# A change to a kernel

A Trainium2 kernel in raw Bass. Each change is traced through the code before it is run; then its result is given, and at the end why.

## The inputs

From the reference program:

~~~python
D_MODEL = 1024
BATCH = 1
SEQ = 1024
DEPTH = 2
DEC_BATCH = 8
DEC_SEQ = 8
PAST_LEN = 1024
PAGE_SIZE = 128
HEAD_DIM = 64
BLK = 128
DILATED = ((128, 1), (512, 4), (2048, 16))
N_DIL = len(DILATED)
H_A = D_MODEL // (2 * HEAD_DIM)
D_A = H_A * HEAD_DIM
QKV_A = N_DIL * 3 * D_A
D_B = D_MODEL // 2
GROUP_CH = 16
G_B = D_B // GROUP_CH
N_STATE = 64
H_C = D_MODEL // HEAD_DIM
KV_C = H_C // 4
WIN_C = 128
D_FF = 4 * D_MODEL
D_PLE = 256
N_AB = (DEPTH + 1) // 2
N_C = DEPTH // 2
RMS_EPS = 1e-6
NEG_INF = -1e30
kernel_name = 'hybrid_dilated_s5_sinkswa_decoder_step'
~~~

The reference program's inputs, by name, type and shape:

~~~text
x_prompt: float32 [1, 1024, 1024]
x_sample: float32 [8, 8, 1024]
cache_a1_kv: float32 [1, 8, 2, 128, 8, 64]
cache_a2_kv: float32 [1, 8, 2, 512, 8, 64]
cache_a3_kv: float32 [1, 8, 2, 1024, 8, 64]
state_b_re: float32 [1, 8, 32, 64]
state_b_im: float32 [1, 8, 32, 64]
cache_c_kv: float32 [1, 8, 2, 128, 4, 64]
p_prompt: float32 [2, 1, 1024, 256]
p_sample: float32 [2, 8, 8, 256]
w_in_ab: float32 [1, 1024, 5120]
w_out_ab: float32 [1, 1024, 1024]
ssm_a_re: float32 [1, 32, 64]
ssm_a_im: float32 [1, 32, 64]
ssm_log_dt: float32 [1, 32]
ssm_b_re: float32 [1, 32, 64, 16]
ssm_b_im: float32 [1, 32, 64, 16]
ssm_c_re: float32 [1, 32, 16, 64]
ssm_c_im: float32 [1, 32, 16, 64]
ssm_d: float32 [1, 512]
w_glu: float32 [1, 512, 512]
b_glu: float32 [1, 512]
w_in_c: float32 [1, 1024, 1536]
sinks_c: float32 [1, 16]
w_out_c: float32 [1, 1024, 1024]
g_pre_mix: float32 [2, 1024]
g_post_mix: float32 [2, 1024]
g_pre_ffn: float32 [2, 1024]
g_post_ffn: float32 [2, 1024]
g_ple: float32 [2, 1024]
w_ff1: float32 [2, 1024, 4096]
w_ff2: float32 [2, 4096, 1024]
w_ple: float32 [2, 256, 1024]
w_ple_gate: float32 [2, 1024, 1024]
~~~

## The kernel

This version passes the check below. Parts that the changes do not touch are left out, as marked.

~~~python
from contextlib import ExitStack, contextmanager
import concourse.bass as bass
from concourse import mybir
from concourse.alu_op_type import AluOpType as ALU
F32 = mybir.dt.float32
F32R = mybir.dt.float32r
ACT = mybir.ActivationFunctionType
AX = mybir.AxisListType.X
P = 128
D_MODEL = 1024
KC = D_MODEL // P
HEAD_DIM = 64
N_STATE = 64
H_A = 8
H_C = 16
NB, NS = 8, 8
SAMPLE = NB * NS
SEQ = 1024
T = SAMPLE + SEQ + 4
CH = T // 3
PADS = SAMPLE + SEQ
DILATION = (1, 4, 16)
ROWS = (128, 512, 1024)
SEEN = (128, 512, 512)
ROWS_C = 128
ST = 16
# ... lines 27 to 29 left out
ROW = 528
# ... lines 31 to 33 left out
L_BLK, N_BLK = 8, SEQ // 8
S5_COLS = N_BLK + NB + 1
W_U, W_QKV, W_GLU, W_OUT = 0, 2, 20, (21, 69)
W_FF, W_PLE, W_GATE = (25, 73), (57, 105), (59, 107)
W_QC, W_KC, W_VC, N_SLOTS = 63, 67, 68, 111
C_GLU, C_D, C_SINK, C_SINKROW, C_EPS, C_ONE, N_PARAM = 80, 84, 88, 104, 105, 106, 107
V_ARE, V_AIM, V_DT, V_X, V_R, V_TH, V_K, V_COS, V_SIN, V_ABR, V_ABI, V_CR, V_CI, V_T1, V_T2, V_T3 = range(16)
V_POW = 16
N_VEC = V_POW + 20
UNITS = ([4] * 2 + ([4] * 2 + [2] * 4) * 3 + [4] + [2] * 4 + [2] + [2, 8] * 15 + [8] + [0, 8] + [2] * 4
         + [2] * 5 + [4] + [2] * 4 + [2] + [2, 8] * 15 + [8] + [0, 8] + [2] * 4)
# ... lines 45 to 51 stand in the diff
        self.sem, self.base, self.extra = sem, 0, 0
    @property
    def at(self):
        return self.base + self.extra
    def add(self, n=1):
        self.extra += n
        return self.at
@contextmanager
def turns(eng, n, per):
    start = {c: c.at for c in per}
    with eng.Fori(0, n) as i:
        for c, k in per.items():
            c.base, c.extra = start[c] + i * k, 0
        yield i
    for c, k in per.items():
        assert c.extra == k, (c.sem, c.extra, k)
        c.base, c.extra = start[c] + n * k, 0
def build(nc, a):
    x_keep = nc.dram_tensor("x_keep", (P, KC, T), F32).ap()
    og = nc.dram_tensor("og", (3, SEQ, ROW), F32).ap()
    qk_keep = nc.dram_tensor("qk_keep", (P, 3, 8, SAMPLE), F32).ap()
    v_keep = nc.dram_tensor("v_keep", (SAMPLE, 3, 512), F32).ap()
    v_turn = nc.dram_tensor("v_turn", (SEQ, 512), F32).ap()
    u_turn = nc.dram_tensor("u_turn", (SAMPLE + SEQ, 512), F32).ap()
    s5_ca = nc.dram_tensor("s5_ca", (P, 2 * ST * 9 * 16), F32).ap()
# ... lines 77 to 82 stand in the diff
            made = []
            for stage in stages:
                with ExitStack() as s:
                    for n, c, dt in stage:
                        made.append(s.enter_context(nc.sbuf_tensor(n, [P, c], dt)))
                    assert sum(c for _, c, _ in stage) <= cols, (name, stage)
            whole = ctx.enter_context(nc.sbuf_tensor(name, [P, cols], F32))
            return whole, *made
        def sb(name, cols, dt=F32):
            return ctx.enter_context(nc.sbuf_tensor(name, [P, cols], dt))
        def sem(name):
            return ctx.enter_context(nc.semaphore(name))
        w_raw = sb("w_raw", SLOT)
        w_hi = [sb(f"w_hi{i}", SLOT, F32R) for i in range(2)]
        w_lo = [sb(f"w_lo{i}", SLOT, F32R) for i in range(2)]
        ident, mean, mask, param = sb("ident", P), sb("mean", P), sb("mask", 3 * P), sb("param", N_PARAM)
# ... lines 99 to 118 stand in the diff
            [("gate_hi", KC * T, F32R)],
            [("xd", KC * T, F32)],
# ... lines 121 to 147 stand in the diff
        full, free = sem("full"), (sem("free0"), sem("free1"))
        const_in = sem("const_in")
        x_half, x_in, x_out, x_made = sem("x_half"), sem("x_in"), sem("x_out"), sem("x_made")
        sq_made, sq_used, sums_read, inv_made = sem("sq_made"), sem("sq_used"), sem("sums_read"), sem("inv_made")
        tail_mm, tail_sq, tail_out, sig_made, kc_used, rst_mm = (
            sem(n) for n in ("tail_mm", "tail_sq", "tail_out", "sig_made", "kc_used", "rst_mm"))
        part_made, part_added, whole_sum = sem("part_made"), sem("part_added"), sem("whole_sum")
        scaled, hi_act, lo_made = sem("scaled"), sem("hi_act"), sem("lo_made")
# ... lines 156 to 158 left out
        turned, zeroed = sem("turned"), sem("zeroed")
        ss_max, vec_arg = sem("ss_max"), sem("vec_arg")
        out_done, kept, v_out, v_turned = sem("out_done"), sem("kept"), sem("v_out"), sem("v_turned")
        sx_in, kv_used, mask_in = sem("sx_in"), sem("kv_used"), sem("mask_in")
        k_in, v_in = (sem("k_in0"), sem("k_in1")), (sem("v_in0"), sem("v_in1"))
        qb_made, ss_mm, ss_masked, ss_exp, ss_norm = (sem(n) for n in ("qb_made", "ss_mm", "ss_masked", "ss_exp", "ss_norm"))
        st_mm, st_taken, spv_mm, spv_taken = (sem(n) for n in ("st_mm", "st_taken", "spv_mm", "spv_taken"))
        ssm_in, vec_act, u_out, ca_made, bt_made, bt_mm, b_evict, k_mm, k_evict, k_made, t_made, ca_parked, b_parked, k_parked, t_parked = (
            sem(n) for n in ("ssm_in", "vec_act", "u_out", "ca_made", "bt_made", "bt_mm", "b_evict", "k_mm", "k_evict",
                             "k_made", "t_made", "ca_parked", "b_parked", "k_parked", "t_parked"))
        kz_in, ub_in, bm_in, ubs_in, t_in, h0_in, d_in, ca_in, ys_out, ys_in = (
            sem(n) for n in ("kz_in", "ub_in", "bm_in", "ubs_in", "t_in", "h0_in", "d_in", "ca_in", "ys_out", "ys_in"))
# ... lines 171 to 177 stand in the diff
        XA, XD, TMP = tiles(xa, KC), tiles(xd, KC), tiles(tmp, 2)
        HH, HL = tiles(h_hi, KC), tiles(h_lo, KC)
        GH, XDL, PLE = tiles(gate_hi, KC), tiles(xd_late, KC), tiles(ple, KC)
        SQ, SQ2 = tiles(tmp, 6), tiles(sq2, 2)
        rs2, sq7 = sq2[:, 0:T], sq2[:, T:2 * T]
        HIDH, HIDL = [tiles(t, 2) for t in hid_hi], [tiles(t, 2) for t in hid_lo]
        ZB, ZH, ZL = tiles(zb_, 4), tiles(z_hi, 4), tiles(z_lo, 4)
        CAE, CA = (t[:, :].rearrange("p (c j k n) -> p c j k n", c=2, j=ST, k=9) for t in (ca_e, ca))
        BT = bt[:, :].rearrange("p (c j k) -> p c j k", c=2, j=ST)
        KP = bt[:, :].rearrange("p (j h k) -> p j h k", j=ST, h=2)
        BB = bb[:, :].rearrange("p (c j n) -> p c j n", c=2, j=ST)
        TE, TT = (t[:, :].rearrange("p (c j b) -> p c j b", c=2, j=ST) for t in (t_e, t_tab))
# ... lines 190 to 215 left out
        def over_tiles(eng, g, per_tile, tile):
# ... lines 217 to 224 left out
            else:
# ... lines 226 to 229 left out
                first = 2 - g // 2
# ... lines 231 to 257 left out
        def _(sp):
# ... lines 259 to 316 left out
            for g in range(3):
                first = W_QKV + 6 * g
# ... lines 319 to 388 left out
            used, smm, masked = Count(kv_used), Count(ss_mm), Count(ss_masked)
            load_values(1, 1)
            def next_keys(z):
                for b in range(2):
                    sp.wait_ge(ss_mm, smm.add())
                    load_keys(z * 2 + b, b)
                sp.wait_ge(ss_masked, masked.add())
                load_mask(z)
            def next_values(z):
# ... lines 398 to 408 stand in the diff
            sp.wait_ge(kz_in, 16)
            for k in range(L_BLK):
                src = u_turn[SAMPLE:SAMPLE + SEQ, :].rearrange("(b s) c -> s b c", s=L_BLK)[L_BLK - 1 - k]
                sp.dma_start(UB[:, k, :], src).then_inc(ub_in, 16)
            sp.dma_start(b_mat[:, :], s5_b).then_inc(bm_in, 16)
            sp.wait_ge(kv_used, 8)
            sp.wait_ge(ss_norm, 4)
            sp.wait_ge(spv_taken, 4)
            for k in range(L_BLK):
                src = u_turn[0:SAMPLE, :].rearrange("(n s) c -> s n c", s=NS)[NS - 1 - k]
                sp.dma_start(UBS[0:NB, k, :], src).then_inc(ubs_in, 16)
            sp.dma_start(t_tab[:, :], s5_t).then_inc(t_in, 16)
            sp.dma_start(h0[:, :], a["h0"]).then_inc(h0_in, 16)
            for k in range(L_BLK):
                sp.dma_start(DM[16 * k:16 * k + 16, :, :], s5_k[:, :, 16 * k:16 * k + P]).then_inc(d_in, 16)
            sp.dma_start(ca[:, :], s5_ca).then_inc(ca_in, 16)
            sp.wait_ge(ys_taken, 8)
            sp.dma_start(ys_turn, ubs[0:NB, :]).then_inc(ys_out, 16)
            sp.wait_ge(ys_out, 16)
            sp.dma_start(ys[0:SAMPLE, :], ys_turn.rearrange("n (s c) -> (n s) c", s=NS)).then_inc(ys_in, 16)
# ... lines 429 to 449 stand in the diff
                    sp.wait_ge(x_out, xout.at)
                    sp.dma_start(XD, x_keep).then_inc(x_in, 16)
# ... lines 452 to 456 left out
                def copy_batch(n, layer=layer):
                    s = bass.ds(n, 1)
                    for g in ((2,) if layer == 0 else (0, 1)):
                        r = ROWS[g]
                        src = a["kt"][g].rearrange("n p (j r) -> n p j r", j=4)
# ... lines 462 to 511 left out
        def _(pool):
            raw, hi, done = Count(raw_in), Count(hi_made), Count(slot_done)
# ... lines 514 to 528 left out
        def _(pe):
# ... lines 530 to 533 left out
            def late(sem_, value):
                if not (isinstance(value, int) and value <= 0):
                    pe.wait_ge(sem_, value)
# ... lines 537 to 560 left out
            def part_of_unit(slot, m, kc, c, XH, XL):
                WH, WL = halves(slot, KC)
# ... lines 563 to 602 left out
            def features(slot, XH, XL, kcs=KC, n_units=2, done=1, arriving=False, after={}, kcs_used=False):
                WH, WL = halves(slot, kcs)
                for m in range(n_units):
                    cols = slice(m * P, m * P + P)
                    s = m % 2
                    late(free[s], u.free[s].at)
                    u.free[s].add()
                    for kc in range(kcs):
                        if arriving and m == 0:
                            pe.wait_ge(lo_made, lo.add())
                        for w, x in ((WH, XH), (WL, XH), (WH, XL)):
                            first, last = kc == 0 and w is WH and x is XH, kc == kcs - 1 and x is XL
                            for c in range(3):
                                mm = pe.matmul(UNIT[s][:, c, :], w[:, kc, cols], x[:, kc, c * CH:(c + 1) * CH],
                                               start=first, stop=last)
                        if kcs_used and m == n_units - 1 and kc < kcs - 1:
                            mm.then_inc(kc_used, 1)
                    if m == n_units - 1:
                        mm.then_inc(slot_done, done)
                        u.done.add(done)
                    else:
                        mm.then_inc(full, 1)
                        u.full.add()
                    if m in after:
                        after[m]()
            def values(slot, XT=HH, XT_LO=HL, arriving=False):
                WH, WL = halves(slot, KC)
                for n, tt in enumerate(((0, 1, 2), (3, 4, 5), (6, 7), (8,))):
# ... lines 631 to 634 left out
                    def part_of(c, kc):
                        XH, XL = tokens[c](XT), tokens[c](XT_LO)
# ... lines 637 to 742 left out
            for g in range(3):
# ... lines 744 to 746 left out
                if g == 0:
# ... lines 748 to 757 left out
                    for r in range(4):
                        if r:
                            pe.wait_ge(k_evict, 2 * r)
                        for k in range(4):
                            for c in range(2):
                                for h in range(2):
                                    rows = slice(64 * h, 64 * h + 64)
# ... lines 765 to 767 left out
                slot_pairs(2, W_QKV + 6 * g + 2, HH, HL)
                u.all_free(pe)
                if g:
                    pe.wait_ge(v_turned, (0, 32, 48)[g])
                attend(g, H_A, XA[:, 4:8, :], V)
# ... lines 773 to 799 stand in the diff
                for n in range(9):
                    o = 0 if n == 0 else 320 + (n - 1) * P
                    out = psum[:, 4 + n // 4, (n % 4) * P:(n % 4 + 1) * P] if n < 8 else psum[:, 3, 384:512]
                    pe.transpose(out, s_sb[:, o:o + P], ident[:, :])
                for g in range(3):
                    mm = pe.transpose(psum[0:64, 3, g * P:g * P + P], s_sb[:, P + 64 * g:P + 64 * g + 64], ident[:, :])
                mm.then_inc(st_mm, 1)
                pe.wait_ge(st_taken, stt_.at)
            def pair_outputs():
                pe.wait_ge(spv_taken, spt_.add() - 1)
# ... lines 810 to 825 stand in the diff
            pair_turned()
            pair_outputs()
            pe.wait_ge(spv_taken, 4)
            pe.wait_ge(ub_in, 16 * L_BLK)
# ... lines 830 to 851 left out
            def block_outputs(r, bank, rows_out, cols, states):
                for k in range(4):
# ... lines 854 to 857 left out
                    for c in range(2):
                        for h in range(2):
                            rows = slice(64 * h, 64 * h + 64)
# ... lines 861 to 872 left out
            for z in range(2):
# ... lines 874 to 885 left out
                for r in (2 * z, 2 * z + 1):
                    pe.wait_ge(y_taken, 2 * (r + 1))
                    for k in range(L_BLK):
                        mm = pe.transpose(psum[:, 2 * r + k // 4, (k % 4) * P:(k % 4 + 1) * P], YT[:, k, r * P:(r + 1) * P], ident[:, :])
# ... lines 890 to 908 stand in the diff
                    def first_sums():
                        for c in range(3):
                            mean_square(c, False)
                    features(W_QC, HL, HH, arriving=True, after={0: first_sums})
# ... lines 913 to 915 left out
                    for t in range(9):
                        first = 0 if t == 8 else SAMPLE + t * P
# ... lines 918 to 984 left out
                features(W_PLE[layer] + 1, PH, PL, kcs=2, n_units=8, done=2,
                         after={1: two_chunks, 2: lambda: mean_square(2, False)})
# ... lines 987 to 993 left out
        def _(act):
            u, squ, lo, scl, tails, rd = Units(), Count(sq_used), Count(lo_made), Count(scaled), Count(tail_mm), Count(sums_read)
            xm, own = Count(x_made), Count(act_own)
            n_s, n_max, n_ptx, n_pt, n_pv, n_o, n_sc = (Count(s) for s in (s_mm, max_made, pt_mm, pt_mm, pv_mm, o_made, w_dif))
            n_turn, n_out = Count(turned), Count(o_out)
            def late(sem_, value):
                if not (isinstance(value, int) and value <= 0):
                    act.wait_ge(sem_, value)
# ... lines 1002 to 1019 left out
            def high(dst, src, ready, n):
                act.wait_ge(ready, n)
                act.activation(dst, src, ACT.Copy).then_inc(hi_act, 1)
# ... lines 1023 to 1122 left out
            for g in range(3):
# ... lines 1124 to 1130 left out
                if g == 0:
                    for r in range(8):
                        act.wait_ge(bt_mm, r + 1)
                        act.activation(bm_e[:, 512 * r:512 * r + 512], psum[:, 6 + r % 2, :], ACT.Copy).then_inc(b_evict, 1)
# ... lines 1135 to 1137 left out
                u.all_free(act)
                if g == 0:
                    act.wait_ge(zeroed, 1)
# ... lines 1141 to 1155 stand in the diff
            act.wait_ge(ut_mm, 9)
            act.activation(UT[:, :, N_BLK:], psum[:, 4, 0:32 * NB].rearrange("p (g b) -> p g b", g=32), ACT.Copy).then_inc(ut_act, 1)
# ... lines 1158 to 1170 left out
            for z in range(2):
# ... lines 1172 to 1181 left out
                for r in (2 * z, 2 * z + 1):
                    act.wait_ge(turn_mm, r + 2)
                    act.activation(ZB[:, r, SAMPLE:PADS].rearrange("p (b s) -> p s b", s=L_BLK),
                                   psum[:, 2 * r:2 * r + 2, :].rearrange("p n (s b) -> p (n s) b", b=N_BLK), ACT.Gelu_apprx_tanh).then_inc(act_own, 1)
                    own.add()
            act.wait_ge(zeroed, 3)
            for m in range(4):
# ... lines 1189 to 1212 stand in the diff
                    act.activation(rst[:, :], psum[:, 6, 0:72].rearrange("p (t k) -> p t k", k=8)[:, :, 0], ACT.Copy).then_inc(act_own, 1)
                    act.wait_ge(act_own, own.add())
                    u.skip(2, 2, 2, 2, 2)
                    for n, tt in enumerate(((0, 1, 2), (3, 4, 5), (6, 7), (8,))):
                        rows = slice(0, SAMPLE) if n == 3 else slice(0, P)
# ... lines 1218 to 1247 left out
                def tail_taken(c):
                    kc, cols = cut(c * KC)
# ... lines 1250 to 1266 left out
                def high_of(X, kind, i):
                    kc, cols = cut(i)
                    act.wait_ge(x_made, xm.add())
                    act.activation(X[:, kc, cols], XA[:, kc, cols], ACT.Copy, scale=G[:, layer, kind, kc:kc + 1]).then_inc(hi_act, 1)
                def square_of(i):
                    kc, cols = cut(i)
# ... lines 1273 to 1354 left out
        def _(dve):
# ... lines 1356 to 1360 left out
            def step(ins):
                ins.then_inc(dve_own, 1)
                dve.wait_ge(dve_own, own.add())
            def late(sem_, value):
                if not (isinstance(value, int) and value <= 0):
                    dve.wait_ge(sem_, value)
            def copy(dst, src):
                return dve.tensor_scalar(dst, src, 1.0, None, ALU.mult)
            def low(dst, src, high_):
                dve.wait_ge(hi_act, hi.add())
                dve.tensor_tensor(dst, src, high_.bitcast(F32), ALU.subtract).then_inc(lo_made, 1)
                lo.add()
# ... lines 1373 to 1505 left out
            def tt(out, x, y, op):
                step(dve.tensor_tensor(out, x, y, op))
# ... lines 1508 to 1617 left out
            for r in range(4):
                dve.wait_ge(k_mm, r + 1)
                for h in range(2):
                    ins = dve.tensor_copy(KP[0:16, 4 * r:4 * r + 4, h, :], psum[0:16, 6 + h, :].rearrange("p (k n) -> p k n", k=4))
# ... lines 1622 to 1631 left out
            for k in range(7):
                n = 1 << k
                ins = powers(n, k + 3, TE[:, 0, :, 0:n], TE[:, 1, :, 0:n], TE[:, 0, :, n:2 * n], TE[:, 1, :, n:2 * n], X3)
                if k < 6:
                    step(ins)
                else:
                    ins.then_inc(t_made, 1)
            dve.wait_ge(t_parked, 16)
            dve.memset(QST, 0.0).then_inc(zeroed, 1)
            u.skip(4, 4)
# ... lines 1642 to 1659 stand in the diff
            def pair_softmax():
                dve.wait_ge(ss_mm, ssm_.at)
                dve.wait_ge(mask_in, mi.add(16))
                late(st_mm, stt_.at)
                stt_.add()
                dve.tensor_tensor(s_sb[:, 0:320], psum[:, 0, 0:320], sm_sb[:, 0:320], ALU.add)
                dve.tensor_tensor(s_sb[:, 320:SK].rearrange("p (b c) -> p b c", b=2), psum[:, 1:3, :],
                                  sm_sb[:, 320:SK].rearrange("p (b c) -> p b c", b=2), ALU.add).then_inc(ss_masked, 1)
                dve.wait_ge(ss_masked, smk.add())
                dve.tensor_reduce(sstat[:, 0:1], s_sb[:, :], AX, ALU.max, negate=True).then_inc(ss_max, 1)
                dve.wait_ge(ss_exp, sse.add())
# ... lines 1671 to 1692 stand in the diff
            dve.memset(HV[:, :, :, 0:1], 0.0).then_inc(zeroed, 1)
            R1, R2, R3, R4 = (rx[:, 1024 * k:1024 * k + 1024].rearrange("p (j b) -> p j b", j=8) for k in range(4))
            dve.wait_ge(t_in, 16)
            for z in range(2):
                js = slice(8 * z, 8 * z + 8)
# ... lines 1698 to 1706 left out
                for j in range(8):
                    r = s5k[:, 8 * z + j:8 * z + j + 1].broadcast_to([P, N_BLK])
                    dve.tensor_tensor_scan(R1[:, j, :], r, R3[:, j, :], 0.0, ALU.mult, ALU.add)
                    ins = dve.tensor_tensor_scan(R2[:, j, :], r, R4[:, j, :], 0.0, ALU.mult, ALU.add)
# ... lines 1711 to 1727 left out
            tt(SX[2], SX[2], SX[3], ALU.add)
            dve.tensor_tensor(STS[:, 0], HV[:, 0, :, N_BLK + 1:], SX[0], ALU.add)
            dve.tensor_tensor(STS[:, 1], HV[:, 1, :, N_BLK + 1:], SX[2], ALU.add)
            dve.tensor_copy(st_o[:, 0:2 * ST].rearrange("p (c j) -> p c j", c=2), HV[:, :, :, N_BLK]).then_inc(state_out, 1)
            dve.wait_ge(turn_mm, 1)
# ... lines 1733 to 1774 stand in the diff
                    for c in range(3):
                        inverse()
                    for m in range(8):
                        u.wait(dve, m % 2 == 1)
                        dve.tensor_tensor(chunked(XA[:, m, :]), UNIT[m % 2], chunked(rs[:, :]), ALU.mult).then_inc(free[m % 2], 1)
# ... lines 1780 to 1794 left out
                    for j in range(2):
                        for o in range(2):
                            for par in range(2):
                                src = XA[64 * par:64 * par + 64, 4 * j + 2 * o:4 * j + 2 * o + 2, 0:SAMPLE]
                                h = 8 * j + 4 * o + par
                                out = QS[64 * o:64 * o + 64, :, j, h:h + 3:2, :]
                                ins = dve.tensor_scalar(out.rearrange("p n y q -> p y n q"), src.rearrange("p y (n q) -> p y n q", n=NB),
# ... lines 1802 to 1807 left out
                    step(dve.tensor_tensor(S, psum[:, 0:4, 0:2 * SKC], tiles(cm_sb, 4), ALU.add))
                    step(dve.tensor_reduce(cstat[:, 0:8], tiles(cs_s, NB), AX, ALU.max, negate=True))
                    dve.tensor_scalar(cstat[:, 0:8], cstat[:, 0:8], nsink[:, 16:17], None, ALU.min).then_inc(ss_max, 1)
                    dve.wait_ge(ss_exp, 5)
                    step(dve.tensor_tensor(cstat[:, 8:16], cstat[:, 8:16], cstat[:, 16:24], ALU.add))
                    step(dve.reciprocal(cstat[:, 24:32], cstat[:, 8:16]))
                    S8 = tiles(cs_s, NB)
                    dve.tensor_tensor(S8, S8, cstat[:, 24:32].unsqueeze(2).broadcast_to([P, NB, SKC]), ALU.mult).then_inc(ss_norm, 1)
                    dve.wait_ge(spv_mm, 1)
                    OC = tiles(ocs, 8)
                    O = psum[:, 0:2, :].rearrange("p b (n c) -> p (b n) c", n=4)
                    for j in range(2):
                        for o in range(2):
                            for par in range(2):
                                src = O[64 * o:64 * o + 64, :, j * 64 + o * 32 + par * 8:j * 64 + o * 32 + 32]
                                for y in range(2):
                                    ins = dve.tensor_copy(
# ... lines 1825 to 1897 left out
def _layouts(i):
# ... lines 1899 to 1950 left out
    params[:, C_GLU:C_GLU + 4] = f("b_glu")[0].reshape(4, P).T
    params[:, C_D:C_D + 4] = f("ssm_d")[0].reshape(4, P).T
    params[:, C_SINK:C_SINK + 16] = f("sinks_c")[0][None, :]
    params[:, C_SINKROW] = np.repeat(f("sinks_c")[0], NS)
# ... lines 1955 to 1961 stand in the diff
        new = [(t // NS == 2 * z + b) & (t % NS <= s) & ((s - t % NS) % d == 0) for d in DILATION]
        r1, r4 = np.arange(128)[None, :], np.arange(512)[None, :]
        smask[z] = np.concatenate([r1 >= s, *new, (r4 >= s) & ((r4 - s) % 4 == 0), (np.arange(512)[None, :] // 64 == s)], 1)
    out["smask"] = np.where(smask, 0, -1e30).astype(np.float32)
    sc_ = np.tile(np.arange(NS), H_C)[:, None]
# ... lines 1967 to 1972 left out
    h0 = [states(f(k)[0].transpose(1, 2, 0)) for k in ("state_b_re", "state_b_im")]
# ... lines 1974 to 1980 left out
    def keys(c):
# ... lines 1982 to 2038 left out
~~~

## The check

Each version is built for the chip and then run in the instruction-level simulator with its race detector on. The run must end, and the outputs must be finite and agree with the reference within bounds. A version can fail by a data race, a semaphore race, a deadlock, NaN or inf, wrong values, a read of memory that it has not written, or a refusal by the build. The simulator fills memory that was never written with NaN and refuses most reads of bytes that still belong to an earlier tile.

## Change 1, to the kernel above

~~~diff
--- before.py
+++ after.py
@@ -45,7 +45,7 @@
 assert len(UNITS) == N_SLOTS
 UNITS_AT = [sum(UNITS[:s]) for s in range(N_SLOTS + 1)]
 LO_GLU = 8 + 4 + 4
-LO_MIXED_A = LO_GLU + 9
+LO_MIXED_A = LO_GLU + 1
 LO_MIXED_C = LO_MIXED_A + 24 + 2 * FF_BLOCKS + 24 + 8 + 9
 class Count:
     def __init__(self, sem):
@@ -77,6 +77,7 @@
     s5_b = nc.dram_tensor("s5_b", (P, 2 * ST * P), F32).ap()
     s5_t = nc.dram_tensor("s5_t", (P, 2 * ST * N_BLK), F32).ap()
     s5_k = nc.dram_tensor("s5_k", (16, 32, 15 * 16), F32).ap()
+    mix = nc.dram_tensor("mix", (SEQ, 512), F32).ap()
     ys_turn = nc.dram_tensor("ys_turn", (NB, NS * 512), F32).ap()
     with ExitStack() as ctx:
         def region(name, cols, *stages):
@@ -99,20 +100,19 @@
         oas = sb("oas", 4 * SAMPLE)
         nsink = sb("nsink", 17)
         s5k = sb("s5k", 3 * ST)
-        (_, tmp, rs, sq2, rst, q_st, sm, pr, pt, o_st, stat, vs_new, ks_new, sstat, ca_e, t_e, xt3, t_tab, h0, st_o, sx,
-         og_in, c_acc, c_w, ktc_sb, vc_in, cm_sb) = region(
+        (_, tmp, rs, sq2, rst, q_st, sm, pr, pt, o_st, stat, vs_new, ks_new, sstat, og_in, c_w, ca_e, t_e, xt3, t_tab, h0, st_o, sx,
+         ktc_sb, vc_in, cm_sb) = region(
             "region_e", 5680,
             [("tmp", 2 * T, F32), ("rs", T, F32), ("sq2", 2 * T, F32), ("rst", 9, F32)],
             [("q_st", 1024, F32), ("sm", 1024, F32), ("pr", 1024, F32), ("pt", 1024, F32),
              ("o_st", ROW, F32), ("stat", 128, F32)],
-            [("vs_new", 3 * 512, F32), ("ks_new", 12 * SAMPLE, F32), ("sstat", 16, F32)],
+            [("vs_new", 3 * 512, F32), ("ks_new", 12 * SAMPLE, F32), ("sstat", 16, F32), ("og_in", 2 * 3 * ROW, F32), ("c_w", 128, F32)],
             [("ca_e", 2 * ST * 9 * 16, F32)],
             [("t_e", 2 * ST * N_BLK, F32), ("xt3", 1024, F32)],
             [("t_tab", 2 * ST * N_BLK, F32), ("h0", 2 * ST * NB, F32), ("st_o", 2 * ST + 2 * ST * NB, F32),
              ("sx", 4 * ST * NB, F32)],
-            [("og_in", 2 * 3 * ROW, F32), ("c_acc", 1024, F32), ("c_w", 128, F32)],
             [("ktc_sb", 2048, F32), ("vc_in", 2048, F32), ("cm_sb", NB * SKC, F32)])
-        (_, hid_hi0, hid_hi1, hid_lo0, hid_lo1, gate_hi, xd, v_sb, sc, ep, bc, bb, _, xt012, ca, ub,
+        (_, hid_hi0, hid_hi1, hid_lo0, hid_lo1, gate_hi, xd, v_sb, sc, ep, bc, bb, _, xt012, mix_in, ca, ub,
          kc_sb, vc_sb, qc_st, on_c) = region(
             "region_d", 9 * 512 + 4 * T,
             [("hid_hi0", 2 * T, F32R), ("hid_hi1", 2 * T, F32R), ("hid_lo0", 2 * T, F32R), ("hid_lo1", 2 * T, F32R)],
@@ -121,27 +121,28 @@
             [("v_sb", 9 * 512, F32), ("sc", N_VEC * ST, F32), ("ep", 5 * 9 * ST, F32),
              ("bc", 4 * ST * 16 + 32, F32), ("bb", 2 * ST * 16, F32)],
             [("e2", 9 * 512 + 1296, F32), ("xt012", 3 * 1024, F32)],
+            [("mix_in", 4096, F32)],
             [("ca", 2 * ST * 9 * 16, F32), ("ub", L_BLK * 512, F32)],
             [("kc_sb", 2 * T, F32), ("vc_sb", 9 * 256, F32), ("qc_st", 2048, F32), ("on_c", 1024, F32)])
         hid_hi, hid_lo = (hid_hi0, hid_hi1), (hid_lo0, hid_lo1)
-        (xa, z_hi, z_lo, sp_t, qb, qs, bt, _, x12, _, bm_e, d_mat, b_mat,
+        (xa, z_hi, z_lo, sp_t, qb, qs, so, c_acc, bt, _, x12, _, bm_e, d_mat, _, b_mat,
          cs_s, cs_t, ocs, cstat) = region(
             "xa", KC * T,
             [("z_hi", 4 * T, F32R), ("z_lo", 4 * T, F32R)],
-            [("sp_t", 12 * P, F32), ("qb", 960, F32), ("qs", 12 * SAMPLE, F32)],
+            [("sp_t", 12 * P, F32), ("qb", 768, F32), ("qs", 12 * SAMPLE, F32), ("so", 256, F32), ("c_acc", 1024, F32)],
             [("bt", 4096, F32), ("e3", 32, F32), ("x12", 2 * 2304, F32)],
             [("e4", 4128, F32), ("bm_e", 4096, F32)],
-            [("d_mat", 4096, F32), ("b_mat", 4096, F32)],
+            [("d_mat", 4096, F32), ("e6", 512, F32), ("b_mat", 4096, F32)],
             [("cs_s", NB * SKC, F32), ("cs_t", 2048, F32), ("ocs", 512, F32), ("cstat", 64, F32)])
-        (_, h_hi, h_lo, xd_late, ple, kt_sb0, kt_sb1, va, s_sb, sm_sb, hv, ut, ubs, ys, rx, _, zb_) = region(
+        (_, h_hi, h_lo, xd_late, ple, kt_sb0, kt_sb1, va, s_sb, sm_sb, hv, ut, rx, ys, ubs, _, zb_) = region(
             "region_bc", 2 * KC * T,
             [("h_hi", KC * T, F32R), ("h_lo", KC * T, F32R)],
             [("xd_late", KC * T, F32), ("ple", KC * T, F32)],
             [("kt_sb0", 4 * sum(SEEN), F32), ("kt_sb1", 4 * sum(SEEN), F32), ("va", 9 * 512, F32), ("s_sb", SK, F32),
              ("sm_sb", SK, F32)],
-            [("hv", 2 * ST * S5_COLS, F32), ("ut", 32 * (N_BLK + NB), F32), ("ubs", L_BLK * 512, F32), ("ys", 512, F32),
-             ("rx", 4 * 1024, F32)],
-            [("e5", KC * T, F32), ("zb", 4 * T, F32)])
+            [("hv", 2 * ST * S5_COLS, F32), ("ut", 32 * (N_BLK + NB), F32), ("rx", 4 * 1024, F32), ("ys", 512, F32),
+             ("ubs", L_BLK * 512, F32)],
+            [("e5", 12 * T, F32), ("zb", 4 * T, F32)])
         kt_sb = (kt_sb0, kt_sb1)
         psum = ctx.enter_context(nc.psum_tensor("psum", [P, 8, 512], F32))
         raw_in, hi_made, split, slot_done = sem("raw_in"), sem("hi_made"), sem("split"), sem("slot_done")
@@ -171,7 +172,9 @@
         ut_mm, ut_act, ut_dve, v_mm, v_taken, ys_mm, ys_taken, hp_made, y_mm, y_taken, turn_mm, state_out = (
             sem(n) for n in ("ut_mm", "ut_act", "ut_dve", "v_mm", "v_taken", "ys_mm", "ys_taken", "hp_made", "y_mm",
                              "y_taken", "turn_mm", "state_out"))
-        w_dif, w_exp, comb_made = sem("w_dif"), sem("w_exp"), sem("comb_made")
+        w_dif, w_exp, comb_made, so_made, mix_back, mix_high, mix_low = (
+            sem(n) for n in ("w_dif", "w_exp", "comb_made", "so_made", "mix_back", "mix_high", "mix_low"))
+        mix_out = (sem("mix_out0"), sem("mix_out1"))
         og_loaded = (sem("og_loaded0"), sem("og_loaded1"))
         def tiles(t, n):
             return t[:, :].rearrange("p (n c) -> p n c", n=n)
@@ -398,11 +401,24 @@
                 for b in range(2):
                     sp.wait_ge(kv_used, used.add())
                     load_values(z * 2 + b, b)
+            def load_outputs(t):
+                sp.dma_start(tiles(og_in, 2)[:, t % 2, :].rearrange("p (g c) -> p g c", g=3),
+                             og[:, P * t:P * t + P, :].rearrange("g p c -> p g c")).then_inc(og_loaded[t % 2], 16)
+            def mixed(t):
+                sp.wait_ge(comb_made, t + 1)
+                sp.dma_start(mix[P * t:P * t + P, :], c_acc[:, t % 2 * 512:t % 2 * 512 + 512]).then_inc(mix_out[t % 2], 16)
+                if t < 6:
+                    load_outputs(t + 2)
+            load_outputs(0)
+            load_outputs(1)
             next_keys(1)
-            with turns(sp, 2, {used: 2, smm: 2, masked: 1}) as z:
-                next_keys(z + 2)
-                next_values(z + 1)
-            next_values(3)
+            for z in range(4):
+                if z < 2:
+                    next_keys(z + 2)
+                if z < 3:
+                    next_values(z + 1)
+                mixed(2 * z)
+                mixed(2 * z + 1)
             sp.wait_ge(u_out, 32)
             for parked in (ca_parked, b_parked, k_parked, t_parked):
                 sp.wait_ge(parked, 16)
@@ -429,21 +445,15 @@
             sp.wait_ge(state_out, 1)
             store(a["st_s"], st_o[:, 2 * ST:])
             store(a["st_p"], st_o[:, 0:2 * ST])
+            sp.wait_ge(mix_out[0], 64)
+            sp.wait_ge(mix_out[1], 64)
+            sp.wait_ge(y_mm, 4)
+            sp.dma_start(mix_in[:, :].rearrange("p (t c) -> p t c", t=8), mix.rearrange("(t p) c -> p t c", p=P)).then_inc(mix_back, 16)
             sp.wait_ge(out_done, stored.at)
-            sp.wait_ge(lo_made, LO_GLU)
-            ogu = Count(comb_made)
-            for t in range(2):
-                sp.dma_start(tiles(og_in, 2)[:, t, :].rearrange("p (g c) -> p g c", g=3),
-                             og[:, P * t:P * t + P, :].rearrange("g p c -> p g c")).then_inc(og_loaded[t], 16)
-            with turns(sp, 3, {ogu: 2}) as t:
-                for b in range(2):
-                    sp.wait_ge(comb_made, ogu.add())
-                    sp.dma_start(tiles(og_in, 2)[:, b, :].rearrange("p (g c) -> p g c", g=3),
-                                 og[:, bass.ds(t * 256 + 256 + P * b, P), :].rearrange("g p c -> p g c"))\
-                        .then_inc(og_loaded[b], 16)
             for layer in range(2):
                 if layer == 0:
                     sp.wait_ge(lo_made, LO_MIXED_A)
+                    sp.wait_ge(mix_low, 8)
                     sp.dma_start(XD, a["xT"]).then_inc(x_in, 16)
                 else:
                     sp.wait_ge(lo_made, LO_MIXED_C)
@@ -773,27 +783,28 @@
             pe.wait_ge(sx_in, 48)
             pe.wait_ge(o_made, n_o.at)
             KSN, VSN = tiles(ks_new, 12), tiles(vs_new, 3)
-            QB, PT = qb[:, :].rearrange("p (g c) -> p g c", g=3), tiles(sp_t, 12)
+            QB, PT = qb[:, :].rearrange("p (g b c) -> p g b c", g=3, b=2), tiles(sp_t, 12)
             qbm, kin, vin, ssm_, sse, stt_, spt_ = Count(qb_made), [Count(s) for s in k_in], [Count(s) for s in v_in], Count(ss_masked), Count(ss_norm), Count(st_taken), Count(spv_taken)
+            som = Count(so_made)
             def pair_scores():
                 for b in range(2):
-                    KT_ = kt_sb[b]
                     pe.wait_ge(qb_made, qbm.add())
                     pe.wait_ge(k_in[b], kin[b].add(48))
-                    if b == 0:
-                        late(ss_masked, ssm_.add() - 1)
-                    rows = slice(64 * b, 64 * b + 64)
-                    def score(out, g, keys):
+                late(ss_masked, ssm_.add() - 1)
+                KK, off = [], 0
+                for g in range(3):
+                    KK.append([kt_sb[b][:, off:off + 4 * SEEN[g]].rearrange("p (j r) -> p j r", j=4) for b in range(2)])
+                    off += 4 * SEEN[g]
+                for n in range(6):
+                    g = n % 3
+                    bank, first, width = (0, P + 64 * g, 64) if n < 3 else (g, 0, SEEN[g])
+                    for b in range(2):
                         for j in range(4):
-                            mm = pe.matmul(out, QB[:, g, j * 64:j * 64 + 64], keys[j], start=j == 0, stop=j == 3)
-                        return mm
-                    off = 0
-                    for g in range(3):
-                        kk = KT_[:, off:off + 4 * SEEN[g]].rearrange("p (j r) -> p j r", j=4)
-                        off += 4 * SEEN[g]
-                        score(psum[rows, g, 0:SEEN[g]], g, [kk[:, j, :] for j in range(4)])
-                        mm = score(psum[rows, 0, P + 64 * g:P + 64 * g + 64], g, [KSN[:, 4 * g + j, :] for j in range(4)])
-                    mm.then_inc(ss_mm, 1)
+                            keys = KSN[:, 4 * g + j, :] if n < 3 else KK[g][b][:, j, :]
+                            mm = pe.matmul(psum[32 * j:32 * j + 32, bank, first:first + width], QB[:, g, b, 32 * j:32 * j + 32], keys,
+                                           start=b == 0, stop=b == 1)
+                        if n == 5:
+                            mm.then_inc(ss_mm, 1)
             def pair_turned():
                 pe.wait_ge(ss_norm, sse.add())
                 pe.wait_ge(st_taken, stt_.add() - 1)
@@ -810,16 +821,19 @@
                 for b in range(2):
                     pe.wait_ge(v_in[b], vin[b].add(208))
                     vb = tiles((va, v_sb)[b], 9)
-                    for j in range(4):
-                        out = psum[:, 6, b * 64 + j * 16:b * 64 + j * 16 + 16]
-                        cols = slice(b * 64 + j * 16, b * 64 + j * 16 + 16)
-                        for g in range(3):
-                            pe.matmul(out, VSN[0:64, g, j * P:(j + 1) * P], PT[0:64, g, cols], start=g == 0, stop=False)
-                        for n in range(9):
-                            mm = pe.matmul(out, vb[:, n, j * P:(j + 1) * P], PT[:, 3 + n, cols], start=False, stop=n == 8)
+                    for n in range(12):
+                        rows = slice(0, 64 if n < 3 else P)
+                        for j in range(4):
+                            v = VSN[0:64, n, j * P:(j + 1) * P] if n < 3 else vb[:, n - 3, j * P:(j + 1) * P]
+                            mm = pe.matmul(psum[32 * j:32 * j + 32, 6, b * P:b * P + P], PT[rows, n, 32 * j:32 * j + 32], v,
+                                           start=n == 0, stop=n == 11)
                     mm.then_inc(kv_used, 1)
+                pe.wait_ge(so_made, som.add())
+                for b in range(2):
+                    mm = pe.transpose(psum[:, 6, 256 + b * P:256 + b * P + P], so[:, b * P:b * P + P], ident[:, :])
+                mm.then_inc(spv_mm, 1)
             pair_scores()
-            with turns(pe, 3, {qbm: 2, kin[0]: 48, kin[1]: 48, vin[0]: 208, vin[1]: 208, ssm_: 1, sse: 1, stt_: 1, spt_: 1}):
+            with turns(pe, 3, {qbm: 2, kin[0]: 48, kin[1]: 48, vin[0]: 208, vin[1]: 208, ssm_: 1, sse: 1, stt_: 1, spt_: 1, som: 1}):
                 pair_turned()
                 pair_scores()
                 pair_outputs()
@@ -890,19 +904,20 @@
                     mm.then_inc(turn_mm, 1)
             pe.wait_ge(lo_made, lo.add(4))
             slot_ready()
-            features(W_GLU, ZH, ZL, kcs=4, n_units=4)
+            def mixed_pair(k):
+                if k == 0:
+                    pe.wait_ge(mix_back, 16)
+                for b in range(2):
+                    t = 2 * k + b
+                    if k:
+                        pe.wait_ge(mix_low, t - 1)
+                    for c in range(4):
+                        mm = pe.transpose(psum[:, 6 + b, c * P:c * P + P], mix_in[:, t * 512 + c * P:t * 512 + c * P + P], ident[:, :])
+                    mm.then_inc(turned, 1)
+            features(W_GLU, ZH, ZL, kcs=4, n_units=4, after={k: lambda k=k: mixed_pair(k) for k in range(4)})
             lo.add(4)
-            cmb = Count(comb_made)
             lo.add()
-            with turns(pe, 4, {cmb: 2, lo: 2}):
-                for b in range(2):
-                    pe.wait_ge(comb_made, cmb.add())
-                    m = lo.add()
-                    pe.wait_ge(lo_made, m - 2)
-                    for k in range(4):
-                        mm = pe.transpose(psum[:, 6 + b, k * P:k * P + P], c_acc[:, b * 512 + k * P:b * 512 + k * P + P],
-                                          ident[:, :])
-                    mm.then_inc(turned, 1)
+            pe.wait_ge(mix_low, 8)
             for layer in range(2):
                 if layer == 1:
                     slot_ready()
@@ -1141,15 +1156,25 @@
                 attend(g, H_A)
             smx, stm, kvu = Count(ss_max), Count(st_mm), Count(kv_used)
             PT = tiles(sp_t, 12)
-            with turns(act, 4, {smx: 1, stm: 1, kvu: 2}):
+            def pair_exp():
                 act.wait_ge(ss_max, smx.add())
                 act.activation(s_sb[:, :], s_sb[:, :], ACT.Exp, bias=sstat[:, 0:1], accum_out=sstat[:, 1:2]).then_inc(ss_exp, 1)
+            def pair_probs_turned():
                 act.wait_ge(st_mm, stm.add())
                 act.wait_ge(kv_used, kvu.at)
-                kvu.add(2)
                 act.activation(PT[0:64, 0:3, :], psum[0:64, 3, 0:384].rearrange("p (g c) -> p g c", g=3), ACT.Copy)
                 act.activation(PT[:, 3:11, :], psum[:, 4:6, :].rearrange("p b (n c) -> p (b n) c", c=P), ACT.Copy)
                 act.activation(PT[:, 11, :], psum[:, 3, 384:512], ACT.Copy).then_inc(st_taken, 1)
+            pair_exp()
+            for z in range(4):
+                pair_probs_turned()
+                if z < 3:
+                    pair_exp()
+                act.wait_ge(kv_used, kvu.add(2))
+                act.activation(so[:, :], psum[:, 6, 0:256], ACT.Copy).then_inc(so_made, 1)
+                for b in range(2):
+                    act.wait_ge(w_dif, n_sc.add())
+                    act.activation(c_w[:, b * 64 + 32:b * 64 + 56], c_w[:, b * 64 + 8:b * 64 + 32], ACT.Exp).then_inc(w_exp, 1)
             for r in range(0, 8, 2):
                 act.wait_ge(ut_mm, r + 1)
                 act.activation(UT[:, 4 * r:4 * r + 4, 0:N_BLK], psum[:, r % 4, :].rearrange("p (g b) -> p g b", g=4), ACT.Copy).then_inc(ut_act, 1)
@@ -1189,24 +1214,20 @@
                 high(ZH[:, m, :], ZB[:, m, :], act_own, own.at)
             lo.add(4)
             act.wait_ge(out_done, OUT_S5)
+            high(HH[:, 0:4, 0:SAMPLE], tiles(oas, 4), spv_taken, 4)
+            lo.add()
             for m in range(4):
                 if m >= 2:
                     act.wait_ge(lo_made, lo.at + m - 1)
                 take(TMP[:, m % 2, :], m, m == 3, ACT.Sigmoid, bias=param[:, C_GLU + m:C_GLU + m + 1])
                 if m:
                     high(HH[:, 3 + m, :], TMP[:, (m - 1) % 2, :], scaled, scl.add())
+                for b in range(2):
+                    act.wait_ge(turned, n_turn.add())
+                    act.activation(HH[:, 0:4, SAMPLE + (2 * m + b) * P:SAMPLE + (2 * m + b + 1) * P],
+                                   psum[:, 6 + b, :].rearrange("p (k c) -> p k c", c=P), ACT.Copy).then_inc(mix_high, 1)
             high(HH[:, 7, :], TMP[:, 1, :], scaled, scl.add())
             lo.add(4)
-            high(HH[:, 0:4, 0:SAMPLE], tiles(oas, 4), spv_taken, 4)
-            lo.add()
-            with turns(act, 4, {n_sc: 2, n_turn: 2}) as t:
-                for b in range(2):
-                    act.wait_ge(w_dif, n_sc.add())
-                    act.activation(c_w[:, b * 64 + 32:b * 64 + 56], c_w[:, b * 64 + 8:b * 64 + 32], ACT.Exp).then_inc(w_exp, 1)
-                for b in range(2):
-                    high(HH[:, 0:4, bass.ds(t * 256 + SAMPLE + P * b, P)],
-                         psum[:, 6 + b, :].rearrange("p (k c) -> p k c", c=P), turned, n_turn.add())
-            lo.add(8)
             for layer in range(2):
                 if layer == 1:
                     act.wait_ge(rst_mm, 1)
@@ -1642,18 +1663,18 @@
             for g in range(3):
                 u.skip(2, 2, 2, 2, 4, 4)
                 attend(g, H_A)
-            smk, mi, ssm_, sse, spv, stt_ = (Count(ss_masked), Count(mask_in), Count(ss_mm), Count(ss_exp), Count(kv_used), Count(st_mm))
-            QSF, QB = qs[:, :].rearrange("p (g j t) -> p g j t", g=3, j=4), qb[:, :].rearrange("p (g c) -> p g c", g=3)
+            smk, mi, ssm_, sse, spv, stt_ = (Count(ss_masked), Count(mask_in), Count(ss_mm), Count(ss_exp), Count(spv_mm), Count(st_mm))
+            QSF, QB = qs[:, :].rearrange("p (g j t) -> p g j t", g=3, j=4), qb[:, :].rearrange("p (g b j c) -> p g b j c", g=3, b=2, j=4)
             dve.wait_ge(sx_in, 48)
             dve.wait_ge(pv_mm, N_A_STEPS)
             step(dve.memset(qb[:, :], 0.0))
             OAS = tiles(oas, 4)
             def pair_queries(z):
+                late(ss_mm, ssm_.at)
                 for b in range(2):
-                    late(ss_mm, ssm_.at)
                     for par in range(2):
                         rows = slice(64 * par, 64 * par + 64)
-                        out = QB[rows].rearrange("p g (j c) -> p g j c", c=80)[:, :, :, 8 * par:8 * par + 8]
+                        out = QB[rows][:, :, b, :, 16 * b + 8 * par:16 * b + 8 * par + 8]
                         ins = dve.tensor_scalar(out, QSF[rows, :, :, bass.ds(z * 16 + b * 8, 8)], HEAD_DIM ** -0.5, None, ALU.mult)
                     ins.then_inc(qb_made, 1)
                     ssm_.add()
@@ -1671,22 +1692,51 @@
                 step(dve.reciprocal(sstat[:, 2:3], sstat[:, 1:2]))
                 dve.tensor_scalar(s_sb[:, :], s_sb[:, :], sstat[:, 2:3], None, ALU.mult).then_inc(ss_norm, 1)
             def pair_taken(z):
-                dve.wait_ge(kv_used, spv.add(2))
+                dve.wait_ge(spv_mm, spv.add())
                 for par in range(2):
                     rows = slice(64 * par, 64 * par + 64)
-                    src = psum[rows, 6, 0:128].rearrange("p (b j c) -> p b j c", b=2, j=4)[:, :, :, 8 * par:8 * par + 8]
-                    out = OAS[rows, :, bass.ds(z * 16, 16)].rearrange("p j (b q) -> p b j q", b=2)
-                    ins = copy(out, src)
-                    if par == 0:
-                        step(ins)
+                    for b in range(2):
+                        at = 16 * b + 8 * par
+                        src = psum[rows, 6, 256 + b * P:256 + b * P + P].rearrange("p (j c) -> p j c", j=4)[:, :, at:at + 8]
+                        ins = copy(OAS[rows, :, z * 16 + b * 8:z * 16 + b * 8 + 8], src)
+                        if not (par and b):
+                            step(ins)
                 ins.then_inc(spv_taken, 1)
             pair_queries(0)
             pair_softmax()
-            with turns(dve, 3, {ssm_: 2, mi: 16, own: 2, smk: 1, sse: 1, spv: 2, stt_: 1}) as z:
-                pair_queries(z + 1)
-                pair_softmax()
+            def combine(t):
+                b = t % 2
+                IN = og_in[:, b * 3 * ROW:(b + 1) * 3 * ROW].rearrange("p (g c) -> p g c", g=3)
+                W = c_w[:, b * 64:b * 64 + 64]
+                acc = c_acc[:, b * 512:b * 512 + 512].rearrange("p (h d) -> p h d", h=8)
+                og_o = [IN[:, g, 0:512].rearrange("p (h d) -> p h d", h=8) for g in range(3)]
+                dve.wait_ge(og_loaded[b], 16 * (t // 2 + 1))
+                nm, ls = IN[:, :, 520:528], IN[:, :, 512:520]
+                tt(W[:, 0:8], nm[:, 0], nm[:, 1], ALU.min)
+                tt(W[:, 0:8], W[:, 0:8], nm[:, 2], ALU.min)
+                E = W[:, 32:56].rearrange("p (g h) -> p g h", g=3)
+                D = W[:, 8:32].rearrange("p (g h) -> p g h", g=3)
+                dve.tensor_tensor(D, W[:, 0:8].unsqueeze(1).broadcast_to([P, 3, 8]), nm, ALU.subtract).then_inc(w_dif, 1)
+                dve.wait_ge(w_exp, n_we.add())
+                tt(E, E, ls, ALU.mult)
+                tt(W[:, 0:8], E[:, 0], E[:, 1], ALU.add)
+                tt(W[:, 0:8], W[:, 0:8], E[:, 2], ALU.add)
+                step(dve.reciprocal(W[:, 56:64], W[:, 0:8]))
+                tt(D, E, W[:, 56:64].unsqueeze(1).broadcast_to([P, 3, 8]), ALU.mult)
+                for g in range(3):
+                    ins = dve.tensor_tensor(og_o[g], og_o[g], D[:, g].unsqueeze(2).broadcast_to([P, 8, HEAD_DIM]), ALU.mult)
+                step(ins)
+                step(dve.tensor_tensor(og_o[1], og_o[0], og_o[1], ALU.add))
+                if t >= 2:
+                    dve.wait_ge(mix_out[b], 16 * (t // 2))
+                dve.tensor_tensor(acc, og_o[1], og_o[2], ALU.add).then_inc(comb_made, 1)
+            for z in range(4):
+                if z < 3:
+                    pair_queries(z + 1)
+                    pair_softmax()
+                combine(2 * z)
+                combine(2 * z + 1)
                 pair_taken(z)
-            pair_taken(3)
             for r in range(1, 8, 2):
                 dve.wait_ge(ut_mm, r + 1)
                 dve.tensor_copy(UT[:, 4 * r:4 * r + 4, 0:N_BLK], psum[:, r % 4, :].rearrange("p (g b) -> p g b", g=4)).then_inc(ut_dve, 1)
@@ -1733,42 +1783,20 @@
             dve.memset(ZB[:, :, PADS:T], 0.0).then_inc(zeroed, 1)
             for m in range(4):
                 low(ZL[:, m, :], ZB[:, m, :], ZH[:, m, :])
+            dve.memset(HH[:, 0:4, PADS:T].bitcast(F32), 0.0)
+            dve.memset(HL[:, 0:4, PADS:T].bitcast(F32), 0.0)
+            low(HL[:, 0:4, 0:SAMPLE], tiles(oas, 4), HH[:, 0:4, 0:SAMPLE])
             for m in range(4):
                 dve.wait_ge(free[m % 2], UNITS_AT[W_GLU] // 2 + m // 2 + 1)
                 dve.tensor_tensor(TMP[:, m % 2, :], TMP[:, m % 2, :], ZB[:, m, :], ALU.mult).then_inc(scaled, 1)
                 low(HL[:, 4 + m, :], TMP[:, m % 2, :], HH[:, 4 + m, :])
+                for b in range(2):
+                    t = 2 * m + b
+                    cols = slice(SAMPLE + t * P, SAMPLE + t * P + P)
+                    dve.wait_ge(mix_high, t + 1)
+                    dve.tensor_tensor(HL[:, 0:4, cols], psum[:, 6 + b, :].rearrange("p (k c) -> p k c", c=P), HH[:, 0:4, cols].bitcast(F32),
+                                      ALU.subtract).then_inc(mix_low, 1)
             u.skip(4)
-            dve.memset(HH[:, 0:4, PADS:T].bitcast(F32), 0.0)
-            dve.memset(HL[:, 0:4, PADS:T].bitcast(F32), 0.0)
-            low(HL[:, 0:4, 0:SAMPLE], tiles(oas, 4), HH[:, 0:4, 0:SAMPLE])
-            ogl = [Count(s) for s in og_loaded]
-            with turns(dve, 4, {ogl[0]: 16, ogl[1]: 16, own: 18, n_we: 2, hi: 2, lo: 2}) as t:
-                for b in range(2):
-                    IN = og_in[:, b * 3 * ROW:(b + 1) * 3 * ROW].rearrange("p (g c) -> p g c", g=3)
-                    W = c_w[:, b * 64:b * 64 + 64]
-                    acc = c_acc[:, b * 512:b * 512 + 512].rearrange("p (h d) -> p h d", h=8)
-                    og_o = [IN[:, g, 0:512].rearrange("p (h d) -> p h d", h=8) for g in range(3)]
-                    dve.wait_ge(og_loaded[b], ogl[b].add(16))
-                    nm, ls = IN[:, :, 520:528], IN[:, :, 512:520]
-                    tt(W[:, 0:8], nm[:, 0], nm[:, 1], ALU.min)
-                    tt(W[:, 0:8], W[:, 0:8], nm[:, 2], ALU.min)
-                    E = W[:, 32:56].rearrange("p (g h) -> p g h", g=3)
-                    D = W[:, 8:32].rearrange("p (g h) -> p g h", g=3)
-                    dve.tensor_tensor(D, W[:, 0:8].unsqueeze(1).broadcast_to([P, 3, 8]), nm, ALU.subtract).then_inc(w_dif, 1)
-                    dve.wait_ge(w_exp, n_we.add())
-                    tt(E, E, ls, ALU.mult)
-                    tt(W[:, 0:8], E[:, 0], E[:, 1], ALU.add)
-                    tt(W[:, 0:8], W[:, 0:8], E[:, 2], ALU.add)
-                    step(dve.reciprocal(W[:, 56:64], W[:, 0:8]))
-                    tt(D, E, W[:, 56:64].unsqueeze(1).broadcast_to([P, 3, 8]), ALU.mult)
-                    for g in range(3):
-                        ins = dve.tensor_tensor(og_o[g], og_o[g], D[:, g].unsqueeze(2).broadcast_to([P, 8, HEAD_DIM]), ALU.mult)
-                    step(ins)
-                    step(dve.tensor_tensor(og_o[1], og_o[0], og_o[1], ALU.add))
-                    dve.tensor_tensor(acc, og_o[1], og_o[2], ALU.add).then_inc(comb_made, 1)
-                for b in range(2):
-                    cols = bass.ds(t * 256 + SAMPLE + P * b, P)
-                    low(HL[:, 0:4, cols], psum[:, 6 + b, :].rearrange("p (k c) -> p k c", c=P), HH[:, 0:4, cols])
             for layer in range(2):
                 if layer == 1:
                     dve.wait_ge(x_out, 16 + 16 * KC)
@@ -1955,7 +1983,7 @@
     params[:, C_EPS], params[:, C_ONE] = EPS, 1
     out["params"] = params
     s = np.tile(np.arange(NS), 2 * H_A)[:, None]
-    b = np.repeat(np.arange(2), 64)[:, None]
+    b = (np.arange(P) // 16 % 2)[:, None]
     t = np.arange(SAMPLE)[None, :]
     smask = np.zeros((4, P, SK), bool)
     for z in range(4):
~~~

### Trace

1. Hunks in order.
 - `LO_MIXED_A` drops from `LO_GLU + 9` to `LO_GLU + 1`.
 - A DRAM tensor `mix` is added.
 - region_e: `og_in` and `c_w` join the `vs_new` stage.
 - region_d: `mix_in` is added at column 0.
 - xa: `so` and `c_acc` join the `sp_t` stage, `qb` shrinks to 768, and `b_mat` moves up by 512.
 - region_bc: `rx` and `ubs` swap places and `zb` moves to 12T.
 - Seven semaphores and `mix_out` are added.
 - SP: output loads and `mixed` run among the key/value loads. `mix_in` is loaded later.
 - PE: scores and outputs use 32-row blocks, `so` is transposed into bank 6, and `mixed_pair` runs inside GLU.
 - ACT: `so` copies and combination exps join the pair loop. Mixed highs move into GLU.
 - DVE: the `qb` layout changes, `combine` joins the pair loop, and `mix_low` work joins GLU.
 - The mask's `b` is now `np.arange(P) // 16 % 2`.

2. Region sums, in columns. region_e's new stage is 1536 + 768 + 16 + 3168 + 128 = 5616, against 5680. xa is 1536 + 768 + 768 + 256 + 1024 = 4352, and the `d_mat` stage is 4096 + 512 + 4096 = 8704, against 8736. region_bc is 4384 + 4352 + 4096 + 512 + 4096 = 17440, and the zb stage is 17472, against 17472. No region grows, and the asserts hold.

3. Scores. For each n, b=0 starts and b=1 stops for each j, at `psum[32 * j:32 * j + 32, ...]`. Could one start clear another open group? Different j are different quadrants, and in bank 0 each n closes before the next opens. The Trainium skill's PSUM page makes the zero region bank × quadrant, so this holds. QB gives batch b columns `16 * b + 8 * par`, zero elsewhere, so the sum over b places row 32j+16b+8par+q. The mask's `np.arange(P) // 16 % 2` gives the same b. `ss_mm` still rises twice: at n=5, b=0 after the last read of kt_sb0, and then at b=1.

4. Outputs. In bank 6, columns 0:256, the b=0 groups run n=0..11 before b=1 starts. ACT copies after `kvu.add(2)`, PE transposes after `so_made` into 256:512, DVE reads after `spv_mm`, and the next PE outputs wait for `spv_taken`. No two engines meet in the bank. After transposing, partitions are the 128 value dimensions and the column within j is 16b+8par+q, which is what `pair_taken` picks.

5. Could the pair loop deadlock? At z=0, SP `next_keys(1)` needs `ss_mm` 1, 2 and mask 1. `next_keys(2)` needs 3, 4 and mask 2, and DVE's `pair_softmax` for pair 1 precedes `combine(0)`. `next_values(1)` needs `kv_used` 2, from PE outputs 0. ACT copies `so`, then serves the two `w_dif`. At z=1, `combine(2)` waits `mix_out[0]` 16 and `og_loaded[0]` 32, both issued in `mixed(0)`. At z=3, `combine(6)` waits 48 and 64, issued by `mixed(4)`. It runs through.

6. GLU. PE issues unit 0, transposes t=0,1, unit 1, then waits `mix_low` 1 and 2. ACT takes unit 0, copies t=0,1, takes unit 1, and makes HH[4] after `scaled` 1. DVE then does low(HL[4]) and raises `mix_low` to 2. No cycle. Could ACT overwrite TMP[0] at m=2 too soon? `lo.at` is 8+4+1 = 13, so it waits for 14, which is low(HL[4]). Closed. The total is 16 + 1 = 17, matching `LO_MIXED_A`. XD additionally waits `mix_low` 8.

7. zb and HL. ZB[m] starts at 13104 + mT, exactly HL[4+m]. DVE multiplies by ZB[m] and raises `scaled`; ACT's high waits for it; DVE's low waits for `hi_act` and then overwrites. Ordered. HL[0:4] lies over rx and the head of ys. ys is transposed before `turn_mm` 1, which DVE has awaited. HH[0:4] over hv follows `zeroed` 3 and the turned outputs.

8. `mix_in` covers region_d 0:4096, over `ca`. Its load waits `y_mm` 4 and both `mix_out` at 64, so the DRAM data and the block outputs are complete. PE waits `mix_back`.

9. Early `load_outputs(0)` and `load_outputs(1)` write region_e 2320:5488, over pr, pt, o_st and stat, and read `og`. The SP lines that would wait for the attention stores are left out, so this stays undecided.

10. Who may still read `c_acc` when its bytes are reused? In xa, c_acc is at 1536 + 768 + 768 + 256 = 3328, to 4352. The t=6 half is 3328:3840 and the t=7 half 3840:4352. `b_mat` now starts at 4608, clear of it. `d_mat` is 0:4096, overlapping all of t=6's half and 256 columns of t=7's.

11. Reader: `sp.dma_start(mix[P * t:P * t + P, :], c_acc[...]).then_inc(mix_out[t % 2], 16)` for t=6 and 7. Writer: `sp.dma_start(DM[16 * k:16 * k + 16, :, :], s5_k[:, :, 16 * k:16 * k + P])`, which is 32 × 128 = 4096 elements per partition, all of `d_mat`, across eight 16-partition blocks.

12. Is the reader's end awaited in between? SP's lines from `mixed(7)` to the DM loads are all printed. The waits are `u_out`, the four parked, `kz_in` 16, `kv_used` 8, `ss_norm` 4 and `spv_taken` 4. `spv_taken` 4 follows DVE's `combine(7)`, so the writes to c_acc are finished, but it says nothing about the DMAs reading them. `combine(6)` and `combine(7)` wait only for 48, covering t=4 and 5. The first wait for 64 is `sp.wait_ge(mix_out[0], 64)`, after the stores of the states and after DM was issued.

13. Does sharing the SP queue order them? The Trainium skill's DMA page gives an earlier descriptor's read as finished only within one queue of one SDMA engine, and nothing across the 16 engines. The mix copy spreads 128 partitions over them, while each DM copy spreads its own 16 partitions over them, so one partition's read and write can sit on different engines. The page names the completion semaphore as the ordering available. The read and the overwrite are unordered.

14. The neighbour: `t_tab` overwrites `og_in` and `vs_new` after the same waits. There the readers are DVE (finished by `comb_made` 8) and PE (finished by `kv_used` 8), so that reuse closes. `so` at 3072:3328 is also closed, by `spv_mm` leading to `spv_taken`.

15. Weighing: arithmetic, counts and bank use trace clean. The step 9 accesses are undecided by the printed lines. The printed fault is DM's load over c_acc while the last two mix copies may still read it. The missing order is there on every schedule, though the time gap may hide stale data. The forecast is a data race in SBUF. The main doubt is whether the detector takes same-queue DMAs as ordered.

Verdict before the run: it fails with a data race (chance of passing: 27 in 100).

### Result

The version failed with a data race.

~~~text
RaceCondition: Single-core race (core 0)
WRITE(d_mat) without proper synchronization with prior op READ(c_acc) that updates mix_out0 to 64, but this WRITE only waited on mix_out0 >= 48. Both are SDMA packets (numbered per (queue, engine) ring, over the whole run, in the order their producers registered them): prior is packets on HWDGE queue of SP (qSPDynamicHW) engines 0,1,2,3,4,5,6,7,8,9,10,11,12,13,14,15 (#234 on engine 0); current is packets on HWDGE queue of SP (qSPDynamicHW) engines 0,1,2,3,4,5,6,7,8,9,10,11,12,13,14,15 (#255 on engine 0): the two DMAs spray these bytes over their engines differently (or the simulator does not k [cut]
Prior Instruction I-527 :  SP DMACopy wait:S[comb_made]>=7 out=[dt.float32@mix_set+393216:[[512, 128], [1, 512]]] in=[dt.float32@c_acc_set:[[1024, 128], [1, 512]]] queue=qSPDynamicHW mode=Copy oob_is_err=True cce_op=AluOpType.bypass single_packet=False ant_dge_precooked=True  update:S[mix_out0]+=16
Current Instruction I-558 :  SP DMACopy out=[dt.float32@d_mat_set:[[4096, 16], [128, 32], [1, 128]]] in=[dt.float32@s5_k_set:[[240, 512], [1, 1], [1, 128]]] queue=qSPDynamicHW mode=Copy oob_is_err=True cce_op=AluOpType.bypass single_packet=False ant_dge_precooked=False  update:S[d_in]+=16
~~~

## Trying a fix

Steps 10 to 13 found it. I-527, issued after `comb_made` 7, is the t=6 copy that brings `mix_out0` to 64; I-558 writes `d_mat` knowing only 48, the value `combine(6)` awaited. The t=7 copy on `mix_out[1]` has the same slip, so both waits for 64 must precede the `DM` loads.

~~~diff
--- before.py
+++ after.py
@@ -431,4 +431,6 @@
             sp.wait_ge(ss_norm, 4)
             sp.wait_ge(spv_taken, 4)
+            sp.wait_ge(mix_out[0], 64)
+            sp.wait_ge(mix_out[1], 64)
             for k in range(L_BLK):
                 src = u_turn[0:SAMPLE, :].rearrange("(n s) c -> s n c", s=NS)[NS - 1 - k]
@@ -446,6 +448,4 @@
             store(a["st_s"], st_o[:, 2 * ST:])
             store(a["st_p"], st_o[:, 0:2 * ST])
-            sp.wait_ge(mix_out[0], 64)
-            sp.wait_ge(mix_out[1], 64)
             sp.wait_ge(y_mm, 4)
             sp.dma_start(mix_in[:, :].rearrange("p (t c) -> p t c", t=8), mix.rearrange("(t p) c -> p t c", p=P)).then_inc(mix_back, 16)
~~~

Four copies at 16 each bring both semaphores to 64, and SP has issued all eight before the moved waits, so no deadlock arises. Both reads of `c_acc` then end before any `DM` load. The later `mix_in` load stays behind the same waits in SP order, so its DRAM read is covered too. No space or count changes. The remaining risk is a later fault in the moved regions or in the GLU stage that this race hid. Chance of passing: 84 in 100.

The patched version failed with a data race.

~~~text
PsumBankConflict: PSUM bank conflict (core 0): PE WRITE(psum) and the earlier DVE READ(psum) both use PSUM bank 0, partitions 0-31, and nothing orders them: the earlier instruction is DVE instruction #1470 and engine PE is only synchronized with DVE instructions through #1458. Two engines may not access one 2048-byte PSUM bank within the same 32-partition quadrant at the same time, reads included and whether or not their bytes overlap (here partitions 0-63 on DVE and 0-127 on PE): the bank is one single-ported RAM per partition and the hardware does not arbitrate. On trn2 the NEFF runs to completion and NRT reports TRAINIUM_NC_ERROR_TYPE_PSUM_COLLISION (NRT_EXEC_COMPLETED_WITH_ERR, code 1004), a colliding read can return corrupted data and a colliding Activation or DVE write is mostly dropped; measured for every pairing of a PE write, an Activation read or write and a DVE read or write in one block, clean across quadrants and across banks. Order the two with a semaphore wait, or put them on different banks. (neuron-cc's scheduler fences such pairs, in a pass concourse does not run; T
~~~

### A second try, on top of the first

The first fault is gone and one that it hid now shows. The new message sets a PE write of bank 0 against DVE's unordered read #1470 on partitions 0-63. The printed place that fits is layer C's copies from `O = psum[:, 0:2, :]`, guarded by `dve.wait_ge(spv_mm, 1)`. The change added `mm.then_inc(spv_mm, 1)` to `pair_outputs`, run four times, so 1 is passed long before layer C. PE knows DVE through #1458, likely the multiply raising `ss_norm`; the twelfth copy after it has `j=1, o=0, par=1, y=1`, the last on those rows, and would be #1470. The wait needs 4 + 1 = 5, as its neighbour `ss_exp` 5 already counts. No other printed fixed count uses `spv_mm`. The message's end is cut.

~~~diff
--- before.py
+++ after.py
@@ -1842,5 +1842,5 @@
                     S8 = tiles(cs_s, NB)
                     dve.tensor_tensor(S8, S8, cstat[:, 24:32].unsqueeze(2).broadcast_to([P, NB, SKC]), ALU.mult).then_inc(ss_norm, 1)
-                    dve.wait_ge(spv_mm, 1)
+                    dve.wait_ge(spv_mm, 5)
                     OC = tiles(ocs, 8)
                     O = psum[:, 0:2, :].rearrange("p b (n c) -> p (b n) c", n=4)
~~~

The pair loop raises `spv_mm` to exactly 4, so 5 arrives only with layer C's own outputs, and the copies then read finished sums after PE's last write there. The old wait of 1 implies at least one increase in that left-out PE code, so 5 is reachable. The remaining risk is a left-out wait on the same semaphore, on ACT for example, or a later fault in layer C. No space total changes. Chance of passing: 88 in 100.

The patched version passed the check.

The passing run confirms both causes together; the version was not run on a chip. The identities given to #1458 and #1470 rest on left-out lines and stay likely. The patch cures both faults, and nothing of the change is undone. It gives up the overlap of the last two output copies with the `UBS`, `t_tab` and `h0` loads, which need no such order. The printed code shows no further place to mend.

## Why change 1 failed

The deciding rule for the first fault is in the Trainium skill's DMA page: nothing orders DMAs across the 16 engines, and a dependent DMA needs the completion semaphore. Before the change `c_acc` lay in `region_e`, away from `d_mat`. A chip lacks the order too and could send overwritten tiles to `mix`; not run.

The second fault falls under the rule that its message states: two engines may not access one bank in the same quadrant at once, reads included, so a semaphore has to order them. A wait for at least a count does that only if earlier increments cannot meet it. Before the change the pair loop left `spv_mm` alone, and `pair_taken` waited for `kv_used`, so 1 could come only from layer C's outputs. With four increments from the pair loop, 1 is already met there. DVE could then also read `O` before its sums were written; 5 counts both uses.

The trace in hindsight. Steps 10 to 13 decided the first fault: the overlap, the missing wait for 64, and no order across engines. The result settles step 15's doubt, since these two DMAs on the same queue were not taken as ordered.

Step 1 is false in "Seven semaphores and `mix_out` are added": `w_dif`, `w_exp` and `comb_made` were already there, so four are new beside the two of `mix_out`. Nothing later rests on that count.

Step 15 is false in "arithmetic, counts and bank use trace clean". The pair loop's four increments of `spv_mm` left `dve.wait_ge(spv_mm, 1)` before `O` already met. The trace missed this second fault; the second run showed it as a bank conflict once the first was mended, and the patched version waits for 5.

Step 9 stayed open on left-out lines; the passing run reported no fault there.

To carry over. When a buffer that DMAs read is moved under a region's next stage, find the full completion wait of its last reads before the first write over its bytes. When increments are added to an existing semaphore, recount every later wait on it.
